# A change to a kernel

A Trainium2 kernel in raw Bass. Each change is traced through the code before it is run; then its result is given, and at the end why.

## The inputs

From the reference program:

~~~python
D_MODEL = 1024
BATCH = 1
SEQ = 256
DEPTH = 1
CHUNK = 64
LEFT_CHUNKS = 8
BAND = (LEFT_CHUNKS + 1) * CHUNK
N_HEADS = 8
HEAD_DIM = 64
ATTN_W = N_HEADS * HEAD_DIM
CONV_W = D_MODEL // 2
CONV_K = 3
MAX_REL_PAST = 256
NUM_REL = (CHUNK - 1) + MAX_REL_PAST + 1
PLE_DIM = 256
N_GROUPS = 4
EXPERTS_PER_GROUP = 8
N_EXPERTS = N_GROUPS * EXPERTS_PER_GROUP
TOP_K = 2
D_EXPERT = 512
BLK = 128
EPS = 1e-6
IN_WIDTHS = [ATTN_W, ATTN_W, ATTN_W, CONV_W, CONV_W, CONV_W, D_MODEL, D_MODEL]
IN_TOTAL = sum(IN_WIDTHS)
SPLITS = [int(v) for v in np.cumsum(IN_WIDTHS)[:-1]]
MEM_LEN = 256
NEG_INF = -1e30
BIG = 1e30
GLA_HEADS = 4
GLA_DK = 64
GLA_DV = 128
GLA_RANK = 16
GLA_TAU = 16.0
GLA_CHUNK = 64
NSA_HEADS = 8
NSA_KV_GROUPS = 2
NSA_HPG = NSA_HEADS // NSA_KV_GROUPS
NSA_DH = 64
CMP_BLOCK = 32
CMP_STRIDE = 16
CMP_HIDDEN = 128
SLC_BLOCK = 64
SLC_TOPK = 16
WINDOW = 512
Q_BLOCK = 128
REL_BUCKETS = 32
REL_MAX_DIST = 2048
XA_HEADS = 4
XA_DH = D_MODEL // XA_HEADS
PEER_HEADS = 8
def setup_inputs(seed=0):
    out = dict(first_inputs(seed))
    for name, value in second_inputs(seed + 1).items():
        if name != "x":
            out[name + "_2"] = value
    return out
def setup_inputs(seed=0):
    import zlib
    import numpy as np
    out = dict(_drawn_inputs(seed))
    spreads = {}
    factors = {'g_q': 4.453,
     'g_k': 8.0,
     'b_group': 4.688,
     'b_router': 6.493,
     'g_ple': 6.606,
     'b_ple_gate': 5.897,
     'norm_mix_2': 2.733,
     'gla_gate_b_2': 2.753,
     'gla_out_norm_2': 4.922,
     'cmp_pos_k_2': 8.0,
     'norm_xattn_2': 8.0,
     'norm_mem_2': 8.0,
     'norm_ffn_2': 23.2,
     'norm_final_2': 7.609,
     'cmp_pos_v_2': 2.942}
    for name, (base, spread) in spreads.items():
        noise = np.random.default_rng([zlib.crc32(name.encode()), seed]).standard_normal(out[name].shape)
        drawn = base * np.exp(spread * noise) if base else spread * noise
        out[name] = jnp.asarray(drawn.astype(out[name].dtype))
    for name, factor in factors.items():
        out[name] = (out[name] * factor).astype(out[name].dtype)
    return out
~~~

## The kernel

This version passes the check below. Parts that the changes do not touch are left out, as marked.

~~~python
from contextlib import ExitStack
import numpy as np
import concourse.bass as bass
from concourse import mybir
F32 = mybir.dt.float32
F32R = mybir.dt.float32r
U32 = mybir.dt.uint32
ALU = mybir.AluOpType
ACT = mybir.ActivationFunctionType
X = mybir.AxisListType.X
P = 128
T = 256
# ... lines 13 to 64 left out
class Chain:
    def __init__(self, eng, sem):
        self.eng, self.sem, self.n = eng, sem, 0
    def __call__(self, ins):
        ins.then_inc(self.sem, 1)
        self.n += 1
        self.eng.wait_ge(self.sem, self.n)
# ... lines 72 to 118 left out
def build(nc, w, buckets, out):
    with ExitStack() as ctx:
# ... lines 121 to 123 left out
        def S(name):
            if name not in sems:
                sems[name] = ctx.enter_context(nc.semaphore(name))
            return sems[name]
        bank = [ctx.enter_context(nc.psum_tensor(f"bank{i}", [P, 512], F32)) for i in range(8)]
# ... lines 129 to 149 left out
        earlier = sb("earlier", [P, P])
# ... lines 151 to 311 left out
        pqT = piece(Q0, PH, T)
        sk_rows = piece(Q0 + 2048, 16, DH)
        skT = piece(Q0 + 3072, PH, P)
        TOP = TABLE - 9984
        sc = piece(40 * T, 16, NKEYS)
        tv = piece(TOP + 2048, TT, 16, TOPK)
        tif = piece(TOP + 2560, TT, 16, TOPK)
        ti = piece(TOP + 3072, TT, 16, TOPK).bitcast(U32)
        NCAND = 4 * TOPK + 12 * 4
        cand = piece(TOP + 3584, TT * PH, NCAND)
        ci = piece(TOP + 5376, TT, PH, TOPK).bitcast(U32)
        cab = piece(TOP + 5632, 4, TT, PH * TOPK).bitcast(U32)
        cabf = piece(TOP + 6656, 4, TT, PH * TOPK)
        low_rows = piece(TOP + 7680, TT, PH * TOPK)
        eq = piece(TOP + 7936, 4 * TOPK, TOPK)
        fin3 = small[:, 0:768].rearrange("p (c t a) -> p c t a", c=3, t=TT)
        cv = small[:, 768:1024].rearrange("p (t a k) -> p t a k", t=TT, a=PH)
        psum16 = small[:, 1024:1056].rearrange("p (c a) -> p c a", c=2)
        gfin = piece(HOT + 1024, D)
        iota16 = iota[:, 0:TOPK]
        TOP_TILES, GATE_FROM, GROUPS_OF_4 = 73, 78, T // 4
        piece_cost = [1.8] * (TT * 16) + [3.8] + [1.3] * (TT * PH - 1) + [4.6] + [3.8] * 8
        pieces_at = [[] for _ in range(NKEYS)]
        for n in range(len(piece_cost)):
            pieces_at[int(sum(piece_cost[:n]) / sum(piece_cost) * TOP_TILES)].append(n)
        gates_at = [[] for _ in range(NKEYS)]
        for g in range(GROUPS_OF_4):
            gates_at[GATE_FROM + g * (NKEYS - GATE_FROM) // GROUPS_OF_4].append(g)
        tile_of = {g: t for t, groups in enumerate(gates_at) for g in groups}
        def gated_before(t):
            return 4 * sum(len(groups) for groups in gates_at[:t])
        def gate_bank(g):
            return bank[g % 4][:, :].rearrange("p (t i) -> p i t", t=4)
        late_tiles = [t for t in range(NKEYS) if gated_before(t)]
        times_gated = {t: n + 1 for n, t in enumerate(late_tiles)}
        first, later = weight_slots()
        NF = len(first)
        MOE_AT, LATE_AT = NF, NF + 3 * EXPERTS
        assert [LATE_AT + m for m, pieces in enumerate(later) if not pieces] == list(BLANKS)
        landed = [[S(f"landed_{r}_{x}") for x in range(2)] for r in range(RING)]
        def moe_unit(b, step, e):
            u = (STEPS * b + step) * BATCH + e
            return MOE_AT + u // 2, u % 2
        def moe_weights(step, e):
            n, x = moe_unit(0, step, e)
            return slot[n % RING][:, 2048 * x:2048 * x + 2048].rearrange("p (k n) -> p k n", n=512)
        def table_ready(eng, n):
            r = n % PR
            slots_before = len(range(r, LATE_AT + len(later), RING))
            eng.wait_ge(landed[r][0], 16 * (slots_before + n // PR + 1))
        def slot_ready(eng, n):
            for x in range(2):
                half_ready(eng, n, x)
        def half_ready(eng, n, x, earlier_loads=0):
            eng.wait_ge(landed[n % RING][x], earlier_loads + 16 * (n // RING + 1))
        def slot_view(n, kt, width):
            return slot[n % RING][:, 0:kt * width].rearrange("p (k n) -> p k n", n=width)
        def col(name, k):
            c = COL[name] + k
            return vecs[:, c:c + 1]
        phases = {}
        def phase_end(eng, key):
            phases[key] = phases.get(key, 0) + 1
            eng.drain().then_inc(S("phase"), 1)
            eng.wait_ge(S("phase"), 3 * phases[key])
        def units_block1():
            for qt in range(TT):
                for head in range(HEADS):
                    r, nb = DH * (head % 2), qt + 1
                    q0 = P * qt
                    yield dict(
                        q=[qT[r:r + DH, head // 2, q0:q0 + P]], k=[kT[r:r + DH, head // 2, 0:P * nb]], n=P * nb,
                        bias=bias1[:, head, P * nb - 1::-1],
                        v=[[z_tok[:, 2, b, DH * head:DH * head + DH] for b in range(nb)]],
                        gate=None, base=r, start=True, last=True,
                        dest=mixT[:, head // 2, q0:q0 + P] if head % 2 else None)
        NSA_UNITS, GLA_TURN_AT = TT * HEADS, 4
        WARM_UNITS = 7
        def nsa_unit(u):
            qt, head = u // HEADS, u % HEADS
            return qt, head, head // 4, P * (qt + 1), slice(DH * (head % 2), DH * (head % 2) + DH)
        def nsa_scores_of(u, b):
            n = nsa_unit(u)[3]
            return b[:, 0:2 * n].rearrange("p (b k) -> p b k", b=2)
        def nsa_probs(u):
            return nsa_p[:, u % DEPTH, 0:2 * nsa_unit(u)[3]]
        def units_cross():
            for head in range(XHEADS):
                for qt in range(TT):
                    q0 = P * qt
                    yield dict(
                        q=[xqT[:, 2 * head + c, q0:q0 + P] for c in range(2)],
                        k=[xkT[:, 2 * head + c, :] for c in range(2)], n=T, bias=None,
                        v=[[xv[:, b, 256 * head + P * c:256 * head + P * c + P] for b in range(2)] for c in range(2)],
                        gate=None, base=0, start=True, last=True, dest=xoT[:, 2 * head:2 * head + 2, q0:q0 + P])
        n1 = len(list(units_block1()))
        ATT1, NSA, CROSS = (0, 0), (n1, HEADS), (n1 + NSA_UNITS, 2 * HEADS)
        SCORE_BANKS = (0, 1)
        def probs_cross(u):
            return att_p[:, u % DEPTH, :] if u % DEPTH < 2 else cross_p3
        def probs_of(u):
            return att_p[:, u % DEPTH, :] if u % DEPTH < 2 else att_p3
        def attention_pe_steps(pe, at, units, banks, probs):
            units = list(units)
            u0, g0 = at
            group = 0
            def score_bank(u):
                return bank[banks[u % len(banks)]]
            def scores(u):
                a = units[u]
                if u >= len(banks):
                    pe.wait_ge(S("att_exp"), u0 + u - len(banks) + 1)
                s = score_bank(u)[:, 0:a["n"]]
                for c, (q, k) in enumerate(zip(a["q"], a["k"])):
                    mm = nc.tensor.matmul(s, lhsT=q, rhs=k, start=c == 0, stop=c == len(a["q"]) - 1)
                mm.then_inc(S("att_scores"), 1)
            def turn(u):
                a = units[u]
                pe.wait_ge(S("att_probs"), u0 + u + 1)
                if u >= 2:
                    pe.wait_ge(S("att_turned"), u0 + u - 1)
                nb = (a["n"] + P - 1) // P
                n = min(P, a["n"])
                for b in range(nb):
                    mm = nc.tensor.transpose(bank[2 + u % 2][0:n, P * b:P * b + P],
                                             probs(u)[:, P * b:P * b + n], ident[:, :])
# ... lines 438 to 523 left out
        NORMS = ["mix", "ffn", "ple", "mix2", "xa", "peer", "fin"]
        def wait_nT(eng, tag, k):
            eng.wait_ge(S("norm_nT"), KT * NORMS.index(tag) + k)
        def norm_act(act, chain, tag, src, added=None):
            for t in range(TT):
                norm_act_rows(act, chain, tag, src, t, added)
        def norm_act_rows(act, chain, tag, src, t, added=None):
# ... lines 531 to 557 left out
        def norm_pe(pe, tag):
            for t in range(TT):
                norm_turn(pe, tag, t)
# ... lines 561 to 586 left out
        def tile_in(eng, tag):
            n = tile_no[tag]
            eng.wait_ge(S("tile_done"), n + 1)
# ... lines 590 to 622 left out
        def layer_act(act, tag, read, before=None, prompt=False):
# ... lines 624 to 707 left out
        def hold_clock(pe, out, n):
            for _ in range(n):
                nc.tensor.matmul(out, lhsT=ident[:, :], rhs=ones[:, :], start=True, stop=True)
        def residual_pe(pe, tag, at, src, norm):
# ... lines 712 to 719 left out
            hold_clock(pe, bank[0][:, P:2 * P], 11)
# ... lines 721 to 731 left out
        def ple_added(t):
            return tile_no["ple", 0, 0] + 4 * (t + 1)
# ... lines 734 to 743 left out
        def _(pe):
# ... lines 745 to 747 left out
            norm_pe(pe, "mix")
# ... lines 749 to 811 left out
            hold_clock(pe, bank[5][:, 0:P], 6)
# ... lines 813 to 816 left out
            hold_clock(pe, bank[1][:, 0:P], 16)
# ... lines 818 to 825 left out
            hold_clock(pe, bank[1][:, 0:P], 9)
            phase_end(pe, "pe")
# ... lines 828 to 875 left out
                pe.wait_ge(S(ready), b + 1)
                for f in range(FT):
                    mm = nc.tensor.transpose(out[:, P * f:P * f + P], v[:, P * f:P * f + P], ident[:, :])
                mm.then_inc(S(turned), 1)
            def scatter(b, half):
                pe.wait_ge(S("out_lo"), 2 * b + half + 1)
                for t in range(TT):
                    for op in (out_hi, out_lo):
                        mm = nc.tensor.matmul(bank[4 + 2 * t + half][:, :], lhsT=pickT[:, b % 2, t, :],
                                              rhs=op[:, 512 * half:512 * half + 512], start=b == 0 and op is out_hi,
                                              stop=b == BATCHES - 1 and op is out_lo, skip_group_check=True)
                mm.then_inc(S("scattered"), 1)
            def mem_sums():
                pe.wait_ge(S("mem_squared"), 1)
                for k in range(KT):
                    mm = nc.tensor.matmul(bank[1][:, 0:T], lhsT=ones[:, :], rhs=mem_sq[:, k, :], start=k == 0,
                                          stop=k == KT - 1)
                mm.then_inc(S("mem_summed"), 1)
            def mem_tile(c, own_banks=False):
                if c % 2 == 0:
                    pe.wait_ge(S("mem_landed"), 16 * (c // 2 + 1))
                if c == 0:
                    pe.wait_ge(S("mem_normed"), 2)
                elif own_banks and c >= 2:
                    pe.wait_ge(S("mem_read"), c - 1)
                for k in range(KT):
                    if c < KT:
                        lhsT, rhs = mem_w[:, k, P * (c % 2):P * (c % 2) + P], memT[:, k, :]
                    else:
                        lhsT, rhs = memT[:, k, P * (c % 2):P * (c % 2) + P], mem_w[:, k, :]
                    mm = nc.tensor.matmul(mem_out(c), lhsT=lhsT, rhs=rhs, start=k == 0, stop=k == KT - 1)
                mm.then_inc(S("mem_done"), 1)
            over = pe.value_load(overfull[0:1, 0:1], min_val=0, max_val=1)
            with pe.If(over < 1):
                for pair in range(4):
                    gather(0, pair)
                for b in range(BATCHES):
                    expert_step(b, 0)
                    turn_pick(b)
                    expert_step(b, 1)
                    pe.wait_ge(S("turned_pick"), b + 1)
                    if b == 0:
                        mem_sums()
                    else:
                        mem_tile(2 * b)
                    expert_step(b, 2)
                    if b == 0:
                        mem_tile(2 * b)
                    mem_tile(2 * b + 1)
                    turn_hidden(b, a1, turn_bank, "a1_ready", "a1_turned")
                    expert_step(b, 3)
                    if b:
                        for half in range(2):
                            scatter(b - 1, half)
                    turn_hidden(b, a3, more_bank, "a3_ready", "a3_turned")
                    expert_step(b, 4)
                    if b // 2 + 1 < BATCHES // 2:
                        for x in range(2):
                            gather(b // 2 + 1, 2 * (b % 2) + x)
# ... lines 935 to 941 stand in the diff
                        for step in (2 * part, 2 * part + 1):
                            for e in range(BATCH):
                                half_ready(pe, *moe_unit(0, step, e), i * 32)
                        for e in range(BATCH):
                            for f in range(FT):
                                n = FT * e + f
                                if part == 0:
                                    pe.wait_ge(S("moe_silu"), i * 16 + (n + 1))
                                elif e == 0:
                                    pe.wait_ge(S("moe_silu"), i * 16 + (FT + 16))
                                else:
                                    pe.wait_ge(S("moe_hidden"), i * 16 + (n + 1))
                                for k in range(KT):
                                    wv = moe_weights(2 * part + k // 4, e)
                                    mm = nc.tensor.matmul(bank[f][:, 0:T], lhsT=wv[:, k % 4, P * f:P * f + P],
                                                          rhs=nT[:, k, :], start=k == 0, stop=k == KT - 1)
                                mm.then_inc(S("moe_products"), 1)
                        pe.drain().then_inc(S("moe_steps"), 2)
                    for step in (4, 5):
                        for e in range(BATCH):
                            half_ready(pe, *moe_unit(0, step, e), i * 32)
                    pe.wait_ge(S("moe_hidden"), i * 16 + (FT + 16))
                    for e in range(BATCH):
                        for c in range(4):
                            t, half = c // 2, c % 2
                            pe.wait_ge(S("moe_added"), i * 16 + (4 * e + c + 1))
                            for f in range(FT):
                                mm = nc.tensor.matmul(bank[4 + c][:, :], lhsT=hid_all[:, e, f, P * t:P * t + P],
                                                      rhs=moe_weights(4 + half, e)[:, f, :], start=f == 0,
                                                      stop=f == FT - 1)
                            mm.then_inc(S("moe_out"), 1)
                    pe.drain().then_inc(S("moe_steps"), 2)
                mem_sums()
                for c in range(MEM_TILES):
                    mem_tile(c, True)
            phase_end(pe, "pe")
            pe.wait_ge(S("ple_in"), 32)
            for k in range(2):
                for t in range(TT):
                    mm = nc.tensor.transpose(bank[7][:, T * k + P * t:T * k + P * t + P],
                                             p_tok[:, t, P * k:P * k + P], ident[:, :])
            mm.then_inc(S("p_turned"), 1)
            hold_clock(pe, bank[0][:, 0:P], 6)
            pe.wait_ge(S("pT_ready"), 1)
            n = LATE_AT + 2
            slot_ready(pe, n)
            for t in range(TT):
# ... lines 989 to 994 stand in the diff
                    n = LATE_AT + j
                    slot_ready(pe, n)
                    tile_no["gate", j, t] = len(tile_no)
                    b, wv = gate_out(j, t), slot_view(n, KT, 512)
                    nc.tensor.matmul(b[:, :], lhsT=ones[0:1, :], rhs=ple_row[0:1, 512 * j:512 * j + 512], start=True,
                                     stop=False)
                    for k in range(KT):
                        mm = nc.tensor.matmul(b[:, :], lhsT=nT[:, k, P * t:P * t + P], rhs=wv[:, k, :], start=False,
                                              stop=k == KT - 1)
                    mm.then_inc(S("tile_done"), 1)
                    if t:
                        spent(n)
            spent(LATE_AT + 2)
            pe.wait_ge(S("gate_ready"), 4)
            norm_turn(pe, "mix2", 0)
            hold_clock(pe, bank[0][:, P:2 * P], 14)
            norm_turn(pe, "mix2", 1)
            hold_clock(pe, bank[4][:, 0:P], 6)
            wait_nT(pe, "mix2", KT)
            n = LATE_AT + 3
            slot_ready(pe, n)
            for m in range(3):
                project_T(pe, ("kv", m), slot_view(n, KT, 384), KT, P * m, P, nT)
            spent(n)
            slot_ready(pe, n + 1)
            wv = slot_view(n + 1, KT, 408)
            project_T(pe, ("kv", 3), wv, KT, P, P, nT)
            for s in range(2):
                for t in range(TT):
                    project_tok(pe, ("vsw", s, t), wv, KT, 256 * s, P, t, nT)
            for t in range(TT):
                project_tok(pe, ("ng", t), wv, KT, 384, 24, t, nT)
            spent(n + 1)
            pe.wait_ge(S("late_in"), 16 * NLATE)
            project_T(pe, ("glr", 0), w_glr, KT, 0, 16, nT)
            for s in range(2):
                mm = nc.tensor.transpose(bank[0][:, SUB * s:SUB * s + SUB], pos_rows[:, s, :], ident[0:SUB, 0:SUB])
            mm.then_inc(S("pos_turned"), 1)
            ports = portions("mix2")
            layer_T(pe, "mix2", "gqk", ports[0:2], 0)
            pe.wait_ge(S("tile_read"), tile_no[("glr", 0)] + 1)
            for c in range(2):
                b = tile_bank(pe, ("loga", c))
                nc.tensor.matmul(b[:, 0:T], lhsT=gate_w2[:, P * c:P * c + P], rhs=glrT[:, :], start=True,
                                 stop=True).then_inc(S("tile_done"), 1)
            for s in range(2):
                layer_tok(pe, "mix2", "gvr", ports[2 + 2 * s:4 + 2 * s], s)
            pe.wait_ge(S("pos_ready"), 1)
            pe.wait_ge(S("tile_read"), tile_no["kv", 3] + 1)
            for m in range(4):
                for g in range(2):
                    mm = nc.tensor.matmul(bank[m][:, T * g:T * g + T], lhsT=sel_dup[:, g, :], rhs=kvT[:, m, :],
                                          start=True, stop=True)
                mm.then_inc(S("dup_done"), 1)
            layer_T(pe, "mix2", "nq", ports[6:8], 0)
            def halves():
                for c in range(2):
                    for r in range(2):
                        yield c, r, slice(DH * r, DH * r + DH)
# ... lines 1054 to 1149 left out
            def nsa_scores(u):
# ... lines 1151 to 1153 left out
                if u < WARM_UNITS:
                    hold_clock(pe, bank[u % 2][:, 0:P], 2)
# ... lines 1156 to 1201 left out
            phase_end(pe, "pe")
# ... lines 1203 to 1205 left out
            hold_clock(pe, bank[5][:, 0:P], 10)
# ... lines 1207 to 1227 left out
            phase_end(pe, "pe")
# ... lines 1229 to 1238 left out
            phase_end(pe, "pe")
# ... lines 1240 to 1248 left out
            phase_end(pe, "pe")
# ... lines 1250 to 1314 left out
        def _(act):
# ... lines 1316 to 1323 left out
            norm_act(act, chain, "mix", h)
# ... lines 1325 to 1368 left out
            norm_act(act, chain, "ffn", h, residual_of("wo"))
# ... lines 1370 to 1380 left out
                nc.scalar.activation(route[:, t, 12:16], route[:, t, 12:16], ACT.Exp, accum_out=route[:, t, 16:17])
                nc.scalar.activation(route[:, t, 18:19], route[:, t, 18:19], ACT.Exp).then_inc(S("gap_exp"), 1)
            act.wait_ge(S("mem_in"), 16)
            nc.scalar.activation(mem_sq[:, :, :], memT[:, :, :], ACT.Square).then_inc(S("mem_squared"), 1)
            phase_end(act, "act")
            over = act.value_load(overfull[0:1, 0:1], min_val=0, max_val=1)
            turn_bank, more_bank = bank[0], bank[1]
            def gather_out(g, pair):
                act.wait_ge(S("gathered"), 4 * g + pair + 1)
                nc.scalar.copy(gathered[:, g % 2, 2 * pair:2 * pair + 2, :].rearrange("p k n -> p (k n)"),
                               (more_bank if pair % 2 else turn_bank)[:, :]).then_inc(S("gath_read"), 1)
            def pick_out(b):
                act.wait_ge(S("pick_turned"), b + 1)
                nc.scalar.copy(pickT[:, b % 2, :, :].rearrange("p t s -> p (t s)"), turn_bank[:, 0:2 * P])
                for e in range(BATCH):
                    rows = slice(SLOTS * e, SLOTS * e + SLOTS)
                    ins = nc.scalar.copy(row_w[rows, b % 2:b % 2 + 1], more_bank[rows, e:e + 1])
                ins.then_inc(S("turned_pick"), 1)
            def half_out(b, x):
                act.wait_ge(S("moe_steps"), STEPS * b + 2 * x + 2)
                nc.scalar.copy((a1, a3)[x], bank[2 + x][:, :]).then_inc(S(("a1_ready", "a3_ready")[x]), 1)
            def silu(b):
                act.wait_ge(S("a1_turned"), b + 1)
                nc.scalar.activation(hid, turn_bank[:, :], ACT.Silu).then_inc(S("silu_ready"), 1)
            def rows_hi(b, half):
                act.wait_ge(S("moe_steps"), STEPS * b + 5 + half)
                if b:
                    act.wait_ge(S("scattered"), 2 * b - 1 + half)
                nc.scalar.activation(out_hi[:, 512 * half:512 * half + 512], bank[2 + half][:, :], ACT.Copy,
                                     scale=row_w[:, b % 2:b % 2 + 1]).then_inc(S("out_hi"), 1)
            def root_mem():
                act.wait_ge(S("mem_summed"), 1)
                nc.scalar.activation(mem_rms, bank[1][:, 0:T], ACT.Sqrt, bias=eps[:, 0:1], scale=1.0 / D).then_inc(
                    S("mem_rooted"), 1)
            def read_mem(c):
                act.wait_ge(S("mem_done"), c + 1)
                if c < KT:
                    dst = xkT[:, c, :]
                else:
                    dst = xv[:, c % 2, T * (c // 2 - 4):T * (c // 2 - 4) + T]
                nc.scalar.copy(dst, mem_out(c)).then_inc(S("mem_read"), 1)
                if c % 2 and c // 2 + 1 < MEM_UNITS:
                    load_mem(c // 2 + 1)
            act.dma_start(ple_row[0:1, :], w["b_ple_gate"]).then_inc(S("ple_in"), 16)
            act.dma_start(p_tok[:, :, :], w["p"][0, 0].rearrange("(t p) d -> p t d", p=P)).then_inc(S("ple_in"), 16)
            with act.If(over < 1):
                for pair in range(4):
                    gather_out(0, pair)
                for b in range(BATCHES):
                    pick_out(b)
                    half_out(b, 0)
                    if b == 0:
                        root_mem()
                    for c in (2 * b, 2 * b + 1):
                        read_mem(c)
                    silu(b)
                    half_out(b, 1)
                    rows_hi(b, 0)
                    if b // 2 + 1 < BATCHES // 2:
                        for x in range(2):
                            gather_out(b // 2 + 1, 2 * (b % 2) + x)
                    rows_hi(b, 1)
            with act.Else():
                act.sem_inc(S("moe_silu"), FT)
                with act.Fori(0, BATCHES) as i:
                    for e in range(BATCH):
                        for f in range(FT):
                            act.wait_ge(S("moe_products"), i * 32 + (FT * e + f + 1))
                            nc.scalar.activation(hid_all[:, e, f, :], bank[f][:, 0:T], ACT.Silu).then_inc(
                                S("moe_silu"), 1)
                root_mem()
                for c in range(MEM_TILES):
                    read_mem(c)
            phase_end(act, "act")
            act.wait_ge(S("p_turned"), 1)
            nc.scalar.copy(pT[:, :, :].rearrange("p k t -> p (k t)"), bank[7][:, :]).then_inc(S("pT_ready"), 1)
            norm_act(act, chain, "ple", h)
            act.dma_start(w_glr[:, :, :], w["w_in_2"][0].rearrange("(k p) n -> p k n", p=P)).then_inc(
                S("late_in"), 16)
            act.dma_start(gate_w2[:, :], w["gla_gate_w2_2"][0]).then_inc(S("late_in"), 16)
            for x, name in enumerate(("k", "v")):
                act.dma_start(cmp_w2[:, x, :], w[f"cmp_{name}_w2_2"][0]).then_inc(S("late_in"), 16)
                act.dma_start(pos_rows[:, x, :], w[f"cmp_pos_{name}_2"][0].rearrange("(i a) d -> i (a d)", a=2)).then_inc(
                    S("late_in"), 16)
                act.dma_start(cmp_w1[:, x, :, :], w[f"cmp_{name}_w1_2"][0].rearrange("(i p) n -> p i n", p=P)).then_inc(
                    S("cmp_w1_in"), 16)
            def gate(t, j):
                act.wait_ge(S("tile_done"), tile_no["gate", j, t] + 1)
                nc.scalar.activation(gate_t[:, t, 512 * j:512 * j + 512], gate_out(j, t)[:, :],
                                     ACT.Sigmoid).then_inc(S("gate_ready"), 1)
            gate(0, 0)
            gate(0, 1)
            layer_first(act, "mix2")
            gate(1, 0)
            norm_act_rows(act, chain, "mix2", h, 0, ple_added)
            gate(1, 1)
            norm_act_rows(act, chain, "mix2", h, 1, ple_added)
            def read_front():
                for m in range(4):
                    b = tile_in(act, ("kv", m))
                    nc.scalar.copy(kvT[:, m, :], b[:, 0:T]).then_inc(S("tile_read"), 1)
                for s in range(2):
                    for t in range(TT):
                        b = tile_in(act, ("vsw", s, t))
                        nc.scalar.copy(v_sw[:, s, t, :], b[:, 0:P]).then_inc(S("tile_read"), 1)
                for t in range(TT):
                    b = tile_in(act, ("ng", t))
                    nc.scalar.activation(nsa_gate[:, t, :], b[:, 0:24], ACT.Sigmoid).then_inc(S("tile_read"), 1)
                b = tile_in(act, ("glr", 0))
                nc.scalar.copy(glrT[:, :], b[0:16, 0:T]).then_inc(S("tile_read"), 1)
                act.wait_ge(S("pos_turned"), 1)
                nc.scalar.copy(posT[:, :, :].rearrange("p s i -> p (s i)"), bank[0][:, 0:2 * SUB]).then_inc(
                    S("pos_ready"), 1)
            def read_in2(q):
                if q < 2:
                    for m in (2 * q, 2 * q + 1):
                        b = tile_in(act, ("gqk", m))
                        nc.scalar.activation(gqkT[:, m, :], b[:, 0:T], ACT.Copy, scale=0.125 if m < 2 else 1.0).then_inc(
                            S("tile_read"), 1)
                if q == 1:
                    for c in range(2):
                        b = tile_in(act, ("loga", c))
                        nc.scalar.activation(loga[:, c, :], b[:, 0:T], ACT.Identity,
                                             bias=col("gla_gate_b_2", c)).then_inc(S("tile_read"), 1)
                if q in (3, 5):
                    s = q // 2 - 1
                    for t in range(TT):
                        b = tile_in(act, ("gvr", s, t))
                        nc.scalar.activation((gv, gr)[s][:, t, :], b[:, :], (ACT.Copy, ACT.Silu)[s]).then_inc(
                            S("tile_read"), 1)
                if q == 2:
                    act.wait_ge(S("tile_read"), tile_no[("loga", 1)] + 1)
                    chain(nc.scalar.activation(log_tmp, loga[:, :, :], ACT.Abs))
                    chain(nc.scalar.activation(log_tmp, log_tmp, ACT.Exp, scale=-1.0))
                    nc.scalar.activation(log_tmp, log_tmp, ACT.Ln, bias=1.0).then_inc(S("log_part"), 1)
                if q == 6:
                    act.wait_ge(S("dup_done"), 4)
                    for s in range(2):
                        nc.scalar.copy(dupT[:, 2 * s:2 * s + 2, :].rearrange("p g t -> p (g t)"), bank[2 + s][:, :])
# ... lines 1520 to 1606 left out
            phase_end(act, "act")
            layer_first(act, "xa")
            norm_act(act, chain, "xa", h, residual_of("wout"))
# ... lines 1610 to 1627 left out
            phase_end(act, "act")
# ... lines 1629 to 1631 left out
            norm_act(act, chain, "peer", h, residual_of("xo"))
# ... lines 1633 to 1640 left out
            phase_end(act, "act")
# ... lines 1642 to 1646 left out
            phase_end(act, "act")
# ... lines 1648 to 1719 left out
        def _(dve):
# ... lines 1721 to 1818 left out
            chain(nc.vector.tensor_tensor(picked[:, :, :], first_of, second_of, ALU.add))
            dve.sem_inc(S("picked_ready"), 1)
            dve.wait_ge(S("gap_exp"), TT)
            nc.vector.reciprocal(route[:, :, 17:18], route[:, :, 16:17])
            chain(nc.vector.tensor_scalar(route[:, :, 19:20], route[:, :, 18:19], 1.0, None, ALU.add))
            chain(nc.vector.reciprocal(route[:, :, 19:20], route[:, :, 19:20]))
            chain(nc.vector.tensor_tensor(route[:, :, 56:57], route[:, :, 19:20], route[:, :, 17:18], ALU.mult))
            chain(nc.vector.tensor_tensor(route[:, :, 57:58], route[:, :, 56:57], route[:, :, 18:19], ALU.mult))
            nc.vector.tensor_tensor(gatew[:, :, :], first_of, spread(route[:, :, 56], EXPERTS), ALU.mult)
            chain(nc.vector.tensor_tensor(second_of, second_of, spread(route[:, :, 57], EXPERTS), ALU.mult))
            chain(nc.vector.tensor_tensor(gatew[:, :, :], gatew[:, :, :], second_of, ALU.add))
            dve.wait_ge(S("rows_counted"), 1)
            counts = bank[0][:, 0:128].rearrange("p (t x) -> p t x", t=TT)[:, :, 0:EXPERTS]
            chain(nc.vector.scalar_tensor_tensor(out=first_of, in0=counts, scalar=1.0, in1=picked[:, :, :],
                                                 op0=ALU.add, op1=ALU.mult))
            chain(nc.vector.tensor_scalar(first_of, first_of, -1.0, None, ALU.add))
            chain(nc.vector.tensor_reduce(fullest[:, :], bank[0][:, 128:128 + EXPERTS], X, ALU.max))
            chain(nc.vector.tensor_scalar(overfull[:, :], fullest[:, :], float(SLOTS), None, ALU.is_gt))
            def one_hots(g):
                nc.vector.tensor_tensor(
                    pick[:, g % 2, :, :].rearrange("p t (e s) -> p t e s", s=SLOTS),
                    iota[:, 0:SLOTS].unsqueeze(1).unsqueeze(1).to_broadcast([P, TT, 2 * BATCH, SLOTS]),
                    spread(place[:, :, 2 * BATCH * g:2 * BATCH * g + 2 * BATCH], SLOTS), ALU.is_equal).then_inc(
                        S("pick_ready"), 1)
            def norm_mem():
                dve.wait_ge(S("mem_rooted"), 1)
                nc.vector.reciprocal(mem_rms, mem_rms).then_inc(S("mem_normed"), 1)
                dve.wait_ge(S("mem_normed"), 1)
                for k in range(KT):
                    ins = nc.vector.scalar_tensor_tensor(out=memT[:, k, :], in0=memT[:, k, :],
                                                         scalar=col("norm_mem_2", k), in1=mem_rms, op0=ALU.mult,
                                                         op1=ALU.mult)
                ins.then_inc(S("mem_normed"), 1)
            one_hots(0)
            dve.sem_inc(S("moe_hidden"), FT)
            dve.sem_inc(S("moe_added"), 4)
            phase_end(dve, "dve")
            over = dve.value_load(overfull[0:1, 0:1], min_val=0, max_val=1)
            def rows_lo(b, half):
                dve.wait_ge(S("out_hi"), 2 * b + half + 1)
                cols = slice(512 * half, 512 * half + 512)
                nc.vector.scalar_tensor_tensor(out=out_lo[:, cols], in0=bank[2 + half][:, :],
                                               scalar=row_w[:, b % 2:b % 2 + 1], in1=out_hi[:, cols].bitcast(F32),
                                               op0=ALU.mult, op1=ALU.subtract).then_inc(S("out_lo"), 1)
            def hid_product(b):
                dve.wait_ge(S("silu_ready"), b + 1)
                dve.wait_ge(S("a3_turned"), b + 1)
                nc.vector.tensor_tensor(hid, hid, bank[1][:, :], ALU.mult).then_inc(S("hid_ready"), 1)
            with dve.If(over < 1):
                one_hots(1)
                norm_mem()
                for b in range(BATCHES):
                    if b % 2 == 0 and 0 < b // 2 < BATCHES // 2 - 1:
                        dve.wait_ge(S("pick_turned"), b)
                        one_hots(b // 2 + 1)
                    hid_product(b)
                    for half in range(2):
                        rows_lo(b, half)
                dve.wait_ge(S("scattered"), 2 * BATCHES)
                for c in range(4):
                    hs = h[:, c // 2, 512 * (c % 2):512 * (c % 2) + 512]
                    nc.vector.tensor_tensor(hs, hs, bank[4 + c][:, :], ALU.add)
            with dve.Else():
                with dve.Fori(0, BATCHES) as i:
                    for e in range(BATCH):
                        for f in range(FT):
                            dve.wait_ge(S("moe_products"), i * 32 + (FT * e + f + 17))
                            nc.vector.tensor_tensor(hid_all[:, e, f, :], hid_all[:, e, f, :], bank[f][:, 0:T],
                                                    ALU.mult).then_inc(S("moe_hidden"), 1)
                    for e in range(BATCH):
                        for c in range(4):
                            t, half = c // 2, c % 2
                            dve.wait_ge(S("moe_out"), i * 16 + (4 * e + c + 1))
                            hs = h[:, t, 512 * half:512 * half + 512]
                            nc.vector.scalar_tensor_tensor(out=hs, in0=bank[4 + c][:, :],
                                                           scalar=gatew[:, t, bass.ds(i * 4 + e, 1)], in1=hs,
                                                           op0=ALU.mult, op1=ALU.add).then_inc(S("moe_added"), 1)
                norm_mem()
            phase_end(dve, "dve")
            norm_dve(dve, chain, "ple", h, "g_ple")
            for t in range(TT):
                for j in range(2):
                    dve.wait_ge(S("gate_ready"), 2 * t + j + 1)
                    b = tile_in(dve, ("ple", j, t))
                    g = gate_t[:, t, 512 * j:512 * j + 512]
                    hs = h[:, t, 512 * j:512 * j + 512]
                    chain(nc.vector.tensor_tensor(g, g, b[:, :], ALU.mult))
                    nc.vector.tensor_tensor(hs, hs, g, ALU.add).then_inc(S("tile_read"), 2)
                norm_rows(dve, chain, "mix2", h, t)
            norm_cols(dve, "mix2", "norm_mix_2")
            def q_diff(level):
                n = LEVELS[level]
                nc.vector.tensor_tensor(decayed_q(q_dec[level], level), decayed_q(bcum, level),
                                        spread(bcum[:, :, n - 1:T - n:n], n), ALU.subtract).then_inc(S("q_diff"), 1)
            def k_diff(level):
                n = LEVELS[level]
                for w in range(1, 4):
                    nc.vector.tensor_tensor(decayed_k(k_of(level, w), level, w),
                                            spread(bcum[:, :, w * n - 1:T:4 * n], w * n),
                                            decayed_k(bcum, level, w), ALU.subtract).then_inc(S("k_diff"), 1)
            def q_product(level):
                dve.wait_ge(S("q_exp"), level + 1)
                v = q_dec[level][:, :, LEVELS[level]:T]
                nc.vector.tensor_tensor(v, v, gqkT[:, 0:2, LEVELS[level]:T], ALU.mult).then_inc(S("q_dec_ready"), 1)
            def k_product(level):
                for w in range(1, 4):
                    dve.wait_ge(S("k_exp"), 3 * level + w)
                    v = decayed_k(k_of(level, w), level, w)
                    nc.vector.tensor_tensor(v, v, decayed_k(gqkT[:, 2:4, :], level, w),
                                            ALU.mult).then_inc(S("k_dec_ready"), 1)
            def diag_diff():
                b = bcum.rearrange("p c (v t) -> p (c v) t", t=FINE)
                for delta in range(1, FINE):
                    ins = nc.vector.tensor_tensor(band(diag, delta), b[:, :, delta:FINE], b[:, :, 0:FINE - delta],
                                                  ALU.subtract)
                ins.then_inc(S("diag_diff"), 1)
            def diag_products():
                dve.wait_ge(S("diag_exp"), 1)
                kv = gqkT[:, 2:4, :].rearrange("p c (v j) -> p (c v) j", j=FINE)
                qv = gqkT[:, 0:2, :].rearrange("p c t -> p (c t)")
                chain(nc.vector.tensor_tensor(diag, diag, kv.unsqueeze(2).to_broadcast([P, 2 * T // FINE, FINE, FINE]),
                                              ALU.mult))
                flat = diag.rearrange("p v t j -> p (v t) j")
                nc.vector.tensor_tensor(flat, flat, spread(qv, FINE), ALU.mult).then_inc(S("diag_ready"), 1)
            def cmp_inputs():
                dve.wait_ge(S("dup_done"), 2)
                dve.wait_ge(S("pos_ready"), 1)
                for s in range(2):
                    for g in range(2):
                        for half in range(2):
                            rows = slice(DH * half, DH * half + DH)
                            kv = bank[s][rows, T * g:T * g + T].rearrange("p (n a) -> p a n", a=CMP_STRIDE)
                            for far in range(2):
                                ins = nc.vector.tensor_tensor(
                                    cmp_in[rows, s, 8 * far:8 * far + 8, g, :], kv[:, half::2, far:far + N_CMP],
                                    spread(posT[rows, s, 8 * far:8 * far + 8], N_CMP), ALU.add)
                    ins.then_inc(S("cmp_in_ready"), 1)
            def decays(q, x):
                if (q, x) == (2, 0):
                    dve.wait_ge(S("log_part"), 1)
                    chain(nc.vector.tensor_scalar(loga[:, :, :], loga[:, :, :], 0.0, None, ALU.min))
# ... lines 1960 to 2091 left out
            phase_end(dve, "dve")
# ... lines 2093 to 2102 left out
            phase_end(dve, "dve")
            residual_dve(dve, chain, "xo", "peer", "norm_ffn_2")
            layer_dve(dve, "peer")
            phase_end(dve, "dve")
            phase_end(dve, "dve")
# ... lines 2108 to 2236 left out
        def _(pool):
# ... lines 2238 to 2257 left out
            pool.drain().then_inc(S("consts"), 1)
# ... lines 2259 to 2272 left out
            pool.drain().then_inc(S("consts"), 1)
# ... lines 2274 to 2278 left out
            pool.drain().then_inc(S("decay_filled"), 1)
# ... lines 2280 to 2340 left out
~~~

## The check

Each version is built for the chip and then run in the instruction-level simulator with its race detector on. The run must end, and the outputs must be finite and agree with the reference within bounds. A version can fail by a data race, a semaphore race, a deadlock, NaN or inf, wrong values, a read of memory that it has not written, or a refusal by the build. The simulator fills memory that was never written with NaN and refuses most reads of bytes that still belong to an earlier tile. The race detector takes semaphore waits and drains, with what follows from them, as order. Queue order serves between TensorE's matmuls and transposes, except in the row-tile case below; on another engine it does not order a compute instruction's write after an earlier compute instruction's read, whatever the distance. It also counts as data races, when nothing orders them, two engines on one PSUM bank and 32-partition quadrant, reads included; two matmuls from different row tiles of one tiling mode into one bank and quadrant; and two Pool instructions in which different Q7 cores both read or both write the same 16 partitions, the cores being counted from each operand's start partition. A wait on an engine's compute instruction covers its earlier compute instructions. Most reads of SBUF or PSUM bytes last written under another tensor's name are refused, padding included.

## Change 1, to the kernel above

~~~diff
--- before.py
+++ after.py
@@ -935,7 +935,7 @@
                     expert_step(b, 5)
                 for half in range(2):
                     scatter(BATCHES - 1, half)
-                hold_clock(pe, bank[0][:, 0:P], 16)
+                hold_clock(pe, bank[0][:, 0:P], 30)
             with pe.Else():
                 with pe.Fori(0, BATCHES) as i:
                     for part in range(2):
@@ -989,6 +989,7 @@
                 for j in range(2):
                     project_tok(pe, ("ple", j, t), slot_view(n, 2, D), 2, 512 * j, 512, t, pT)
             norm_pe(pe, "ple")
+            hold_clock(pe, bank[0][:, 0:P], 5)
             wait_nT(pe, "ple", KT)
             for t in range(TT):
                 for j in range(2):
~~~

### Trace

1. Hunk one, `before.py` line 938: `hold_clock(pe, bank[0][:, 0:P], 16)` becomes 30 at the tail of the `pe.If(over < 1)` branch. It touches bank 0, columns 0 to 127, and no semaphore. Hunk two adds `hold_clock(pe, bank[0][:, 0:P], 5)` between `norm_pe(pe, "ple")` and `wait_nT(pe, "ple", KT)`. It touches the same 128 columns and has no wait or increment.

2. `hold_clock` issues `nc.tensor.matmul(out, lhsT=ident[:, :], rhs=ones[:, :], start=True, stop=True)` n times. Each trip overwrites all 128 partitions of the 128 columns with the product of `ident` and `ones`. Operands and output shape match the existing calls, so legality is unchanged. A start matmul also clears the written-bits of the whole bank in the quadrants it writes, as the Trainium skill's PSUM page states.

3. Hunk one: can another engine still be using bank 0 when trips 17 to 30 run? In this branch bank 0 is `turn_bank`. ACT's last read of it is `silu(b)` of the last batch, which comes before `rows_hi(b, 0)` and `rows_hi(b, 1)` in ACT's order. Each `rows_hi` increments `out_hi`. DVE's `rows_lo` waits for `out_hi` at `2 * b + half + 1` and increments `out_lo`. PE's `scatter(BATCHES - 1, half)` waits for `out_lo` at `2 * b + half + 1`. With eight batches, taken from 32 experts in groups of four, the last waits are 15 and 16.

4. Those waits put `silu(7)` and the last `pick_out` before trip 1. The first `gather_out` calls are earlier still. The DVE additions after the scatter read `bank[4 + c]`, banks 4 to 7. The last `read_mem` is also before `silu(7)` in ACT order. After the branch, `phase_end(pe, "pe")` drains PE and waits for all three engines. Trips 17 to 30 therefore write a free bank, closed by `pe.wait_ge(S("out_lo"), 2 * b + half + 1)`.

5. Hunk two: what lives in bank 0 after `norm_pe(pe, "ple")`? That function runs `norm_turn(pe, tag, t)` for t = 0 and 1. The body of `norm_turn` is left out, so its banks must be inferred from printed neighbours. Eight k blocks by T = 256 columns make 2048 fp32 columns, which is four banks of 512.

6. The printed mix2 sequence is `norm_turn(pe, "mix2", 0)`, `hold_clock(pe, bank[0][:, P:2 * P], 14)`, `norm_turn(pe, "mix2", 1)`, `hold_clock(pe, bank[4][:, 0:P], 6)`, `wait_nT(...)`. Between the turns the hold avoids columns 0:P and uses P:2P, which the second turn would overwrite. After both turns it leaves bank 0 for bank 4. This fits a layout in which k = 0 has token tile 0 at bank 0 columns 0:P and tile 1 at P:2P, with the turns filling banks 0 to 3. `residual_pe` likewise uses `bank[0][:, P:2 * P]`.

7. Could "ple" use different banks? `norm_turn(pe, tag, t)` is the same helper. The four `("ple", j, t)` tiles made before the norm stay unread until DVE has `gate_ready`, so four further banks are held then. Four banks for ple tiles and four for the transposes fill PSUM, which leaves no idle bank 0 at this point. If bank 0 instead held a ple tile, the added writes would destroy that tile.

8. Does something order the consumer before the five matmuls? The transposes must be evacuated from PSUM by another engine to make `nT`, and that is signalled through `norm_nT`. PE's wait for it, `wait_nT(pe, "ple", KT)`, stands after the new line. PE completes the transposes and goes straight on to write `bank[0][:, 0:P]`.

9. The first trip therefore overwrites block k = 0, tile 0 while the reader is only then released. The third and fifth trips repeat it. PE's own queue order covers its earlier transposes but not the other engine's read. Two engines on one bank and quadrant without order is a race even at different columns, and here the columns also coincide. The existing `hold_clock(pe, bank[0][:, 0:P], 6)` after `p_turned` stands before the norm and is a different case.

10. A clobbered block would also give wrong finite values in `nT`, but the unordered accesses exist on every schedule and the race detector meets them first. There is no new wait, so no deadlock and no semaphore race arises. Hunk one is harmless. The forecast is a data race on PSUM bank 0 after the ple transposes. The remaining doubt is the unseen body of `norm_turn`.

Verdict before the run: it fails with a data race (chance of passing: 5 in 100).

### Result

The version failed with a data race.

~~~text
PsumBankConflict: PSUM bank conflict (core 0): DVE READ(bank0) and the earlier PE WRITE(bank0) both use PSUM bank 0, partitions 0-31, and nothing orders them: the earlier instruction is PE instruction #2508 and engine DVE is only synchronized with PE instructions through #2497.
Prior Instruction I-3850 :  PE Matmult out=[dt.float32@bank0_set:[[512, 128], [1, 128]]] in=[dt.float32@ones_set:[[128, 128], [1, 128]], dt.float32@ident_set:[[128, 128], [1, 128]]] start_tensor_calc=True stop_tensor_calc=True tile_size=(128, 128) tile_position=(0, 0) 
Current Instruction I-15308 : DVE TensorScalarPtr wait:S[norm_turned]>=9 out=[dt.float32@nT_set:[[2048, 128], [1, 256]]] in=[dt.float32@bank0_set:[[512, 128], [1, 256]], dt.float32@vecs_set+72:[[128, 128], [1, 1]]] op0=AluOpType.mult reverse0=False op1=AluOpType.bypass reverse1=False apply_transpose=False is_tensor_scalar_addr=False is_scalar_tensor_tensor=False is_tensor_tensor_scan=False negate_second_output=False  update:S[norm_nT]++1
~~~

## Trying a fix

Steps 8 and 9 found this fault: the added hold has no wait on `norm_nT`. PE #2508 wrote bank0; the DVE multiply reading it into `nT` knew PE only through #2497, by `norm_turned` at 9. The hold needs a wait for the reads of bank 0, likely blocks 0 and 1.

~~~diff
--- before.py
+++ after.py
@@ -990,4 +990,5 @@
                     project_tok(pe, ("ple", j, t), slot_view(n, 2, D), 2, 512 * j, 512, t, pT)
             norm_pe(pe, "ple")
+            wait_nT(pe, "ple", 2)
             hold_clock(pe, bank[0][:, 0:P], 5)
             wait_nT(pe, "ple", KT)
~~~

The wait at 16 + 2 puts the DVE reads of the first two blocks before the five matmuls, which still run before the full wait. The 11 instructions from #2497 to #2508 fit six further transposes and five holds, so two blocks share a bank. The risk is the left-out code: another block in bank 0, or a second engine raising `norm_nT`, would leave a race. The wait needs nothing from PE after the transposes, so a deadlock is unlikely. Chance of passing: 90 in 100.

The patched version passed the check.

The run confirms that the wait orders the DVE reads of bank 0 before the five matmuls; the patched version was not run on a chip. It cures the fault and keeps both holds; only the five added matmuls now wait for the reads of the first two blocks. The count of 2 rested on a guess at the left-out norm code, which the pass bears out. The hold of 30 passed only together with this patch.

## Why change 1 failed

The check, and the PSUM page of the Trainium skill, forbid two engines unordered on one bank and 32-partition quadrant. Before the change, PE's next printed instruction after `norm_pe(pe, "ple")` was the wait for all the reads. A chip would be exposed too: an overlap raises `PSUM_COLLISION` and can corrupt the read, and a late read would get the product of `ident` and `ones`.

The trace in hindsight. The forecast was right, and by the real cause. Step 8 decided it, and it holds. Step 9 is wrong in two details: counting six transposes and five holds after the last instruction DVE had waited for, the read was released before the first added matmul, and all five trips write the same 128 columns, not just the first, third and fifth. Neither changes the verdict. Steps 5 to 7 rested on the left-out `norm_turn`, inferring banks from the mix2 holds; step 7's full-PSUM count was a guess. The message settles the doubt about bank 0: DVE reads 256 columns of it, likely both token tiles of one k block. Steps 3 and 4 clear the hold of 30 by the last `out_lo` waits, 15 and 16, and the patched version passed with that hold in place.

To carry over. When a filler matmul is added after transposes into PSUM, check that no other engine can still be using its bank in the quadrants that it writes, or that a wait before the filler, directly or through other waits, orders that use ahead of it.
